# A change to a kernel

A Trainium2 kernel in Tile. Each change is traced through the code before it is run; then its result is given, and at the end why.

## The inputs

From the reference program:

~~~python
D_MODEL = 1024
BATCH = 1
SEQ = 1024
DEPTH = 2
N_MIXERS = 2
EPS = 1e-6
A_EXPAND = 2
A_WIDTH = A_EXPAND * D_MODEL
A_CHUNK = 128
A_HEADS = 16
A_HEAD_DIM = A_WIDTH // A_HEADS
B_GROUPS = ((128, 1), (512, 4), (2048, 16))
B_N_GROUPS = len(B_GROUPS)
B_HEADS = 16
B_HEAD_DIM = 64
B_WIDTH = B_HEADS * B_HEAD_DIM
B_QKV = B_N_GROUPS * 3 * B_WIDTH
B_TOTAL_HEADS = B_N_GROUPS * B_HEADS
REL_BUCKETS = 32
REL_EXACT = 8
REL_MAX_DISTANCE = 1024
N_A_LAYERS = (DEPTH + 1) // 2
N_B_LAYERS = DEPTH // 2
NEG_INF = -1e30
kernel_name = "hybrid_gmlp_dilated_attn_encoder"
_drawn_inputs = setup_inputs
def setup_inputs(seed: int = 0) -> dict:
    key = jax.random.key(seed)
    ks = jax.random.split(key, 16)
    f32 = jnp.float32
    x = jax.random.normal(ks[0], (BATCH, SEQ, D_MODEL), f32)
    norm_pre = 1.0 + 0.1 * jax.random.normal(ks[1], (DEPTH, D_MODEL), f32)
    norm_post = 1.0 + 0.1 * jax.random.normal(ks[2], (DEPTH, D_MODEL), f32)
    a_w_in = jax.random.normal(ks[3], (N_A_LAYERS, D_MODEL, 3 * A_WIDTH), f32) * D_MODEL ** -0.5
    a_w_s = jax.random.normal(ks[4], (N_A_LAYERS, A_HEADS, A_CHUNK, A_CHUNK), f32) * A_CHUNK ** -0.5
    a_b_s = 1.0 + 0.1 * jax.random.normal(ks[5], (N_A_LAYERS, A_HEADS, A_CHUNK), f32)
    a_vnorm_g = 1.0 + 0.1 * jax.random.normal(ks[6], (N_A_LAYERS, A_WIDTH), f32)
    a_vnorm_b = 0.1 * jax.random.normal(ks[7], (N_A_LAYERS, A_WIDTH), f32)
    a_w_out = jax.random.normal(ks[8], (N_A_LAYERS, A_WIDTH, D_MODEL), f32) * A_WIDTH ** -0.5
    b_w_in = jax.random.normal(ks[9], (N_B_LAYERS, D_MODEL, B_QKV + B_WIDTH), f32) * D_MODEL ** -0.5
    b_w_out = jax.random.normal(ks[10], (N_B_LAYERS, B_WIDTH, D_MODEL), f32) * B_WIDTH ** -0.5
    rel_bias = 0.5 * jax.random.normal(ks[11], (REL_BUCKETS, B_TOTAL_HEADS), f32)
    return {"x": x, "norm_pre": norm_pre, "norm_post": norm_post,
            "a_w_in": a_w_in, "a_w_s": a_w_s, "a_b_s": a_b_s,
            "a_vnorm_g": a_vnorm_g, "a_vnorm_b": a_vnorm_b, "a_w_out": a_w_out,
            "b_w_in": b_w_in, "b_w_out": b_w_out, "rel_bias": rel_bias}
def setup_inputs(seed=0):
    import zlib
    import numpy as np
    out = dict(_drawn_inputs(seed))
    spreads = {}
    factors = {}
    for name, (base, spread) in spreads.items():
        noise = np.random.default_rng([zlib.crc32(name.encode()), seed]).standard_normal(out[name].shape)
        drawn = base * np.exp(spread * noise) if base else spread * noise
        out[name] = __import__('jax').numpy.asarray(drawn.astype(out[name].dtype))
    for name, factor in factors.items():
        out[name] = (out[name] * factor).astype(out[name].dtype)
    return out
~~~

## The kernel

This version passes the check below. Parts that the changes do not touch are left out, as marked.

~~~python
import heapq
import math
from contextlib import ExitStack
import numpy as np
import concourse.bass as bass
import concourse.tile as tile
from concourse import mybir
from concourse._compat import with_exitstack
from concourse.masks import make_identity
F32 = mybir.dt.float32
F32R = mybir.dt.float32r
I32 = mybir.dt.int32
AF = mybir.ActivationFunctionType
OP = mybir.AluOpType
S = 1024
D = 1024
W2 = 2048
P = 128
NH = 16
EPS = 1e-6
BIG = 1e30
HALF_W = 64
DIL = (1, 4, 16)
VLEN = (384, 768, 256)
VOFF = (0, 384, 1152)
def t5_bucket(rel):
    half, exact, far = 16, 8, 1024
    n = np.abs(rel)
    nf = np.maximum(n, 1).astype(np.float32)
    large = exact + (np.log(nf / np.float32(exact)) / np.float32(math.log(far / exact))
                     * np.float32(half - exact)).astype(np.int32)
    large = np.minimum(large, half - 1)
    return np.where(rel > 0, half, 0) + np.where(n < exact, n, large)
def bias_selectors():
    sel = np.zeros((33, sum(VLEN)), np.float32)
    def put(col, rel, d, ok):
        if ok and abs(rel) <= HALF_W:
            sel[int(t5_bucket(np.array(rel * d))), col] = 1.0
        else:
            sel[32, col] = 1.0
# ... lines 41 to 49 left out
class Plan:
    def __init__(self):
        self.now = 0.0
        self.heap = []
        self.n = 0
    def at(self, t, f, *a):
        heapq.heappush(self.heap, (t, self.n, f, a))
        self.n += 1
    def after(self, dt, f, *a):
        self.at(self.now + dt, f, *a)
    def step(self):
        t, _, f, a = heapq.heappop(self.heap)
        f(*a)
    def run(self):
        while self.heap and self.heap[0][0] <= self.now:
            self.step()
    def until(self, cond):
        while not cond():
            self.now = max(self.now, self.heap[0][0])
            self.step()
    def drain(self):
        while self.heap:
            self.now = max(self.now, self.heap[0][0])
            self.step()
class Pieces:
    def __init__(self, nc, plan, wpool, nb):
        self.nc, self.plan, self.wpool, self.nb = nc, plan, wpool, nb
        self.specs, self.raws, self.tiles = [], {}, {}
        self.loaded = self.split = self.taken = self.freed = 0
        self.busy = False
    def source(self, rpool, nr):
        self.rpool, self.nr = rpool, nr
    def add(self, kind, fn, ready=None):
        self.specs.append((kind, fn, ready))
    def _load(self):
        kind, fn, _ = self.specs[self.loaded]
        if kind == "dram":
            raw = self.rpool.tile([P, 512], F32, name="raw", tag="raw", bufs=self.nr)
            dst, src = fn(raw)
            self.nc.sync.dma_start(dst, src)
            self.raws[self.loaded] = raw
        self.loaded += 1
    def _split(self):
        kind, fn, ready = self.specs[self.split]
        if ready is not None and not ready():
            self.busy = True
            self.plan.until(ready)
            self.busy = False
        w = self.wpool.tile([P, 2, 512], F32R, name="wt", tag="wt")
        if kind == "dram":
            src, hi, lo = self.raws.pop(self.split), w[:, 0], w[:, 1]
        else:
            src, hi, lo = fn(w)
        self.nc.scalar.activation(hi, src, AF.Copy)
        self.nc.vector.tensor_tensor(lo, src, hi.bitcast(F32), op=OP.subtract)
        self.tiles[self.split] = w
        self.split += 1
    def pump(self):
        while not self.busy:
            if self.loaded < len(self.specs) and len(self.raws) < self.nr:
                self._load()
            elif self.split < self.loaded and self.split < self.freed + self.nb:
                kind, _, ready = self.specs[self.split]
                if kind != "dram" and ready is not None and not ready() and self.split > self.taken:
                    return
                self._split()
            else:
                return
    def take(self):
        while self.split <= self.taken:
            if self.loaded <= self.split:
                self._load()
            self._split()
        w = self.tiles.pop(self.taken)
        self.taken += 1
        return w
    def free(self, n=1):
        self.freed += n
        self.plan.after(0.6, self.pump)
@with_exitstack
def encoder_block(ctx: ExitStack, tc: tile.TileContext, x, norm_pre, norm_post, a_w_in, a_w_s,
# ... lines 131 to 133 left out
    PSUM = bass.MemoryType.PSUM
    DRAM = bass.MemoryType.DRAM
# ... lines 136 to 138 left out
    b_w_in, b_w_out = b_w_in[0], b_w_out[0]
    plan = Plan()
    ctx.enter_context(tc.manual_schedule())
    const = ctx.enter_context(tc.tile_pool(name="const", bufs=1))
    wpool = ctx.enter_context(tc.tile_pool(name="wpool", bufs=8))
    rpool = ctx.enter_context(tc.tile_pool(name="rpool", bufs=1))
    hpool = ctx.enter_context(tc.tile_pool(name="hpool", bufs=1))
    ps = ctx.enter_context(tc.tile_pool(name="ps", bufs=2, space=PSUM))
    dram = ctx.enter_context(tc.tile_pool(name="dram", bufs=1, space=DRAM))
    pc = Pieces(nc, plan, wpool, 8)
    def bank(tag):
        return ps.tile([P, 512], F32, name="ps" + tag, tag=tag)
    def rows(ap, r0, n, c0, c1, step=1):
        cols = ap.shape[-1]
        return bass.AP(tensor=ap.tensor, offset=ap.offset + r0 * cols + c0,
                       ap=[[step * cols, n], [1, c1 - c0]])
    def bcast_row(ap, off, n):
        return bass.AP(tensor=ap.tensor, offset=ap.offset + off, ap=[[0, P], [1, n]])
    def w_rows(w, k0, c0):
        pc.add("dram", lambda raw: (raw, rows(w, k0, P, c0, c0 + 512)))
    def w_cols(w, c0):
        cols = w.shape[-1]
        for k in range(2):
            def fn(raw, k=k):
                src = bass.AP(tensor=w.tensor, offset=w.offset + k * 512 * cols + c0,
                              ap=[[cols, P], [128 * cols, 4], [1, 128]])
                return raw.rearrange("p (k n) -> p k n", k=4), src
            pc.add("dram", fn)
    def mm(o, l, r, start, stop, cost):
        nc.tensor.matmul(o, l, r, start=start, stop=stop)
        plan.now += cost
    def dmm(o, l, r, start, stop):
        mm(o, l, r, start, stop, 0.2157)
        plan.run()
    def bmm(o, l, r, start, stop, n=256):
        mm(o, l, r, start, stop, n * 0.000427)
    def tr(o, i):
        nc.tensor.transpose(o, i, ident)
        plan.now += 0.109
    def act(o, i, f=AF.Copy, **k):
        nc.scalar.activation(o, i, f, **k)
    def tt(o, a, b, op, e=None):
        (e or nc.vector).tensor_tensor(o, a, b, op=op)
    def stt(o, a, s, b, op0, op1):
        nc.vector.scalar_tensor_tensor(o, a, s, b, op0=op0, op1=op1)
    def ts(o, a, s1, op0, s2=None, op1=None):
        if op1 is None:
            nc.vector.tensor_scalar(o, a, s1, None, op0=op0)
        else:
            nc.vector.tensor_scalar(o, a, s1, s2, op0=op0, op1=op1)
    small = ctx.enter_context(tc.tile_pool(name="small", bufs=2))
    def rsqrt(src, n, scale):
        def tmp(nm, dt=F32, bufs=2):
            return small.tile([P, 8], dt, name=nm, bufs=bufs)[:, :n]
        a = tmp("ra")
        ts(a, src, 0.5 * scale, OP.mult, 0.5 * EPS, OP.add)
        i = tmp("ri", I32)
        ts(i, a.bitcast(I32), 1, OP.logical_shift_right)
        y = tmp("ry", I32)
        ts(y, i, -1.0, OP.mult, float(0x5F3759DF - (1 << 22) - (1 << 31)), OP.add)
        y = y.bitcast(F32)
        for it in range(3):
            t = tmp("rt")
            if n == 1:
                stt(t, y, a, y, OP.mult, OP.mult)
            else:
                tt(t, y, y, OP.mult)
                tt(t, t, a, OP.mult)
            z = tmp("rz") if it < 2 else tmp("rs", bufs=4)
            stt(z, t, 1.5, y, OP.subtract, OP.mult)
            y = z
        return y
    ident = const.tile([P, P], F32, name="ident")
    make_identity(nc, ident)
    ones = const.tile([P, P], F32R, name="ones")
    nc.vector.memset(ones.bitcast(F32), 1.0)
    vgb = const.tile([P, 2, NH], F32, name="vgb")
# ... lines 216 to 221 left out
    hTh = hTl = None
    def new_h():
        return (hpool.tile([P, 8, S], F32R, name="hTh", tag="hTh"),
                hpool.tile([P, 8, S], F32R, name="hTl", tag="hTl"))
    def h_transposes(xn, i, half, hi, lo, tag="T"):
        b = bank(tag)
        for k in range(4):
            tr(b[:, 128 * k:128 * k + 128], xn[:, 512 * half + 128 * k:512 * half + 128 * k + 128])
        b3 = b.rearrange("p (k s) -> p k s", k=4)
        dh = hi[:, 4 * half:4 * half + 4, 128 * i:128 * i + 128]
        dl = lo[:, 4 * half:4 * half + 4, 128 * i:128 * i + 128]
        act(dh, b3)
        tt(dl, b3, dh.bitcast(F32), OP.subtract)
    gvs = ExitStack()
    gvp = gvs.enter_context(tc.tile_pool(name="gvp", bufs=1, reuse_waits="tile"))
    gv = gvp.tile([P, 8, W2], F32, name="gv")
    bst = gvp.tile([P, 8, 4, 6], F32, name="bst")
    mv = gvp.tile([P, 8, 2], F32, name="mv")
    hTh, hTl = new_h()
    prep = ExitStack()
    pp = prep.enter_context(tc.tile_pool(name="prep", bufs=1, side="right", reuse_waits="tile"))
    gpre = pp.tile([P, D], F32, name="gpre")
    xss = pp.tile([P, 8], F32, name="xss")
    pc.source(pp, 8)
    xt = [gv[:, i, D:2 * D] for i in range(8)]
    def x_load(i):
        nc.sync.dma_start(xt[i], rows(x, 128 * i, P, 0, D))
    def x_square(i):
        act(gv[:, i, 0:D], xt[i], AF.Square, accum_out=xss[:, i:i + 1])
    def x_norm(i, n):
        r = rsqrt(xss[:, i:i + n], n, 1.0 / D)
        for k in range(n):
            stt(xt[i + k], xt[i + k], r[:, k:k + 1], gpre, OP.mult, OP.mult)
# ... lines 255 to 265 left out
    def v_evac(b, i, c):
        o = gv[:, i, 512 * c:512 * c + 512]
        act(o, b, AF.Gelu_apprx_tanh)
        nc.vector.bn_stats(bst[:, i, c, :], o)
# ... lines 270 to 297 left out
    bp = bvs.enter_context(tc.tile_pool(name="bp", bufs=1, side="right", reuse_waits="tile"))
    vec = dram.tile([NH, sum(VLEN)], F32, name="vec")
    toep = [dram.tile([NH, P, n], F32, name=f"toep{g}") for g, n in enumerate(VLEN)]
    tab = bp.tile([33, 3 * NH], F32, name="tab")
    selt = bp.tile([33, sum(VLEN)], F32, name="selt")
    vect = bp.tile([NH, sum(VLEN)], F32, name="vect")
    nc.gpsimd.dma_start(selt, sel)
    nc.vector.memset(tab, BIG)
    tab0 = bp.tile([32, 3 * NH], F32, name="tab0")
    nc.gpsimd.dma_start(tab0, rel_bias)
    ts(tab[0:32], tab0, -1.0, OP.mult)
    def bias_vec(k):
        g, c0, n = ((0, 0, 384), (1, 384, 384), (1, 768, 384), (2, 1152, 256))[k]
        b = bank("D")
        nc.tensor.matmul(b[:NH, :n], tab[:, NH * g:NH * g + NH], selt[:, c0:c0 + n], start=True,
                         stop=True)
        plan.now += 0.7
        act(vect[:, c0:c0 + n], b[:NH, :n])
# ... lines 316 to 318 left out
    def toep_fill(g, h):
        nc.sync.dma_start(toep[g][h:h + 4],
                            vec[h:h + 4, VOFF[g]:VOFF[g] + VLEN[g]].unsqueeze(1).to_broadcast(
                                [4, P, VLEN[g]]))
# ... lines 323 to 326 left out
        bs = [bank(t) for t in ("S", "T", "O", "S", "T", "O", "D", "D")]
# ... lines 328 to 339 left out
    sp = sps.enter_context(tc.tile_pool(name="sp", bufs=2, side="right", reuse_waits="tile"))
    vrow = sp.tile([2 * NH, P], F32, name="vrow", bufs=1)
    nc.sync.dma_start(vrow[0:NH], a_vnorm_g.rearrange("o (h d) -> (o h) d", h=NH))
    nc.sync.dma_start(vrow[NH:2 * NH], a_vnorm_b.rearrange("o (h d) -> (o h) d", h=NH))
    def vgb_tr():
        b = bank("T")
        nc.tensor.transpose(b[:, :2 * NH], vrow, ident[:2 * NH, :2 * NH])
        act(vgb.rearrange("p a h -> p (a h)"), b[:, :2 * NH])
    plan.after(2.0, vgb_tr)
    lnr = {}
    def ln_stats():
        for i in range(8):
            nc.vector.bn_aggr(mv[:, i, :], bst[:, i].rearrange("p c k -> p (c k)"))
        lnr["r"] = rsqrt(mv[:, :, 1], 8, 1.0)
    def ln_apply(i):
        ts(gv[:, i, :], gv[:, i, :], mv[:, i, 0:1], OP.subtract, lnr["r"][:, i:i + 1], OP.mult)
    ln_stats()
    for i in range(8):
        plan.after(3.0 + 2.2 * i, ln_apply, i)
    def dense(hh_evac, halves=(0, 1), w=None):
        own = w is None
        if own:
            w = (pc.take(), pc.take())
        for hh in halves:
            b = bank("D")
            for k in range(8):
                c = slice(128 * (k % 4), 128 * (k % 4) + 128)
                s = slice(512 * hh, 512 * hh + 512)
                wk = w[k // 4]
                dmm(b, wk[:, 0, c], hTh[:, k, s], k == 0, False)
                dmm(b, wk[:, 0, c], hTl[:, k, s], False, False)
                dmm(b, wk[:, 1, c], hTh[:, k, s], False, k == 7)
            hh_evac(b, hh)
        if own:
            pc.free(2)
    done_a = set()
    def spatial(h, ug, t0, dt):
        vs, sg, T = {}, {}, {}
        hc = slice(128 * h, 128 * h + 128)
        def ws_load():
            T["w"] = sp.tile([P, P], F32, name="wsr")
            nc.sync.dma_start(T["w"], a_w_s[h])
            T["b"] = sp.tile([P, P], F32, name="bsr")
            nc.sync.dma_start(T["b"], bcast_row(a_b_s, h * P, P))
        def ws_tr():
            b = bank("T")
            tr(b[:, :128], T["w"])
            T["wt"] = sp.tile([P, 2, P], F32R, name="wst")
            act(T["wt"][:, 0], b[:, :128])
            tt(T["wt"][:, 1], b[:, :128], T["wt"][:, 0].bitcast(F32), OP.subtract)
        def ws_sum():
            b = bank("T")
            bmm(b[:, :256], ones, T["wt"].rearrange("p a q -> p (a q)"), True, True)
            T["t2"] = sp.tile([P, P], F32, name="t2")
            stt(T["t2"], b[:, :128], vgb[:, 1, h:h + 1], T["b"], OP.mult, OP.add)
            stt(T["t2"], b[:, 128:256], vgb[:, 1, h:h + 1], T["t2"], OP.mult, OP.add)
        def v_split(e):
            if e == 0:
                vs["v"] = sp.tile([P, 2, 8, P], F32R, name="vs", bufs=1)
                act(vs["v"][:, 0], gv[:, :, hc])
            else:
                tt(vs["v"][:, 1], gv[:, :, hc], vs["v"][:, 0].bitcast(F32), OP.subtract)
        def mix(cc):
            b = bank("S")
            for k in range(2):
                c = 2 * cc + k
                bmm(b[:, 256 * k:256 * k + 256], vs["v"][:, 0, c], T["wt"].rearrange("p a q -> p (a q)"),
                    True, False)
                bmm(b[:, 256 * k:256 * k + 256], vs["v"][:, 1, c], T["wt"].rearrange("p a q -> p (a q)"),
                    False, True)
            g = sp.tile([P, 2, P], F32, name="sg")
            b4 = b.rearrange("p (c a q) -> p c a q", c=2, a=2)
            t2 = T["t2"][:, None, :].to_broadcast([P, 2, P])
            stt(g, b4[:, :, 0], vgb[:, 0, h:h + 1], t2, OP.mult, OP.add)
            stt(g, b4[:, :, 1], vgb[:, 0, h:h + 1], g, OP.mult, OP.add)
            tt(gv[:, 2 * cc:2 * cc + 2, hc], g,
               ug[:, 256 * cc:256 * cc + 256].rearrange("p (c q) -> p c q", c=2), OP.mult)
            if cc == 3:
                done_a.add(h)
# ... lines 419 to 425 left out
    for h in range(NH):
        u = sp.tile([P, S], F32, name="us")
        g = sp.tile([P, S], F32, name="gs")
# ... lines 429 to 433 left out
        spatial(h, u, plan.now + 0.5, 3.0)
    def out_pieces(sh, ch, kts, ysrc, w):
        for kt in kts:
            ysrc(kt, sh)
            w_rows(w, 128 * kt, 512 * ch)
    def out_group(kts, tiles, tags, evac):
        bs = [bank(t) for t in tags]
        n = len(kts)
        for q, kt in enumerate(kts):
            yp = pc.take()
            wp = pc.take()
            for i, t in enumerate(tiles):
                c = slice(128 * t, 128 * t + 128)
                dmm(bs[i], yp[:, 0, c], wp[:, 0], q == 0, False)
                dmm(bs[i], yp[:, 0, c], wp[:, 1], False, False)
                dmm(bs[i], yp[:, 1, c], wp[:, 0], False, q == n - 1)
                if q == n - 1:
                    evac(bs[i], t)
            pc.free(2)
    def y_a(kt, sh):
        def fn(w):
            v = gv[:, :, 128 * kt:128 * kt + 128].rearrange("p c (b t) -> p t c b", t=8)
            d = w.rearrange("p a (t c b) -> p a t c b", t=4, c=8)
            return v[:, 4 * sh:4 * sh + 4], d[:, 0], d[:, 1]
        pc.add("sbuf", fn, lambda: kt in done_a)
    ORDER = [(0, 0, (0, 1, 2, 3)), (0, 1, (0, 1, 2, 3)), (1, 0, (0, 1, 2, 3)), (1, 1, (0, 1)),
             (1, 1, (2, 3))]
    TAGS = [("D", "D", "O", "O"), ("S", "S", "T", "T"), ("D", "D", "O", "O"), ("S", "S"), ("D", "D")]
    for sh, ch, _ in ORDER:
        out_pieces(sh, ch, range(NH), y_a, a_w_out)
    x1d = dram.tile([8, P, D], F32, name="x1d")
    hnew = {}
    chs = ExitStack()
    cp = {}
    def post(layer, sh, t, g_post, g_pre):
        T = {}
        i = 4 * sh + t
        y, ss = cp["y", i], cp["ss", i]
        def load():
            T["x"] = cp["pool"].tile([P, D], F32, name="xr")
            if layer == 0:
                nc.sync.dma_start(T["x"], rows(x, i, P, 0, D, 8))
            else:
                nc.sync.dma_start(T["x"], x1d[i])
        def norm():
            s = small.tile([P, 1], F32, name="sss")
            tt(s, ss[:, 0:1], ss[:, 1:2], OP.add)
            T["r"] = rsqrt(s, 1, 1.0 / D)
            stt(y, y, T["r"], g_post, OP.mult, OP.mult)
        def resid():
            tt(y, y, T["x"], OP.add)
            if layer == 1:
                nc.sync.dma_start(rows(out, i, P, 0, D, 8), y)
                return
            nc.sync.dma_start(x1d[i], y)
            T["s2"] = small.tile([P, 1], F32, name="ss2")
            act(T["x"], y, AF.Square, accum_out=T["s2"])
        def norm2():
            r = rsqrt(T["s2"], 1, 1.0 / D)
            stt(T["x"], y, r, g_pre, OP.mult, OP.mult)
        t0 = plan.now
        load()
        plan.at(t0 + 0.5, norm)
        plan.at(t0 + 3.0, resid)
        if layer == 0:
            plan.at(t0 + 6.0, norm2)
            for half in range(2):
                plan.at(t0 + 9.5 + half, lambda half=half: h_transposes(
                    T["x"], i, half, hnew["h"], hnew["l"]))
            plan.at(t0 + 10.6, lambda: cp.__setitem__("n", cp["n"] + 1))
    def out_evac(b, sh, ch, t, layer, gaps):
        i = 4 * sh + t
        if ch == 0:
            cp["y", i] = cp["pool"].tile([P, D], F32, name="yo", bufs=4)
            cp["ss", i] = cp["pool"].tile([P, 2], F32, name="yss", bufs=8)
        act(cp["y", i][:, 512 * ch:512 * ch + 512], b)
        junk = cp["pool"].tile([P, 512], F32, name="junk", bufs=1)
        act(junk, b, AF.Square, accum_out=cp["ss", i][:, ch:ch + 1])
        if ch == 1:
            plan.after(gaps * t, post, layer, sh, t, cp["gp"], cp["gq"])
    out_a_started = False
    for (sh, ch, tiles), tags in zip(ORDER, TAGS):
        if not out_a_started:
            out_a_started = True
            def open_chain():
                sps.close()
                cp["pool"] = chs.enter_context(tc.tile_pool(name="cp", bufs=2, side="right",
                                                            reuse_waits="tile"))
                cp["gp"] = cp["pool"].tile([P, D], F32, name="gp", bufs=1)
                nc.sync.dma_start(cp["gp"], bcast_row(norm_post, 0, D))
                cp["gq"] = cp["pool"].tile([P, D], F32, name="gq", bufs=1)
                nc.sync.dma_start(cp["gq"], bcast_row(norm_pre, D, D))
                cp["n"] = 0
                hnew["h"], hnew["l"] = new_h()
            plan.after(25.0, lambda: (plan.until(lambda: len(done_a) == NH), open_chain()))
        if (sh, ch) == (1, 0):
            pass
        out_group(range(NH), tiles, tags,
                  lambda b, t: out_evac(b, sh, ch, t, 0, 6.0 if sh == 0 else 0.5))
    if stop == "A":
        plan.drain()
        t = cp["pool"].tile([P, D], F32, name="xr")
        for i in range(8):
            nc.sync.dma_start(t, x1d[i])
            nc.sync.dma_start(rows(out, i, P, 0, D, 8), t)
        chs.close()
# ... lines 540 to 542 left out
    hTh, hTl = hnew["h"], hnew["l"]
    NP = NH // 2
    for p in range(NP):
        for g in range(3):
            for part in (2, 0, 1):
                w_cols(b_w_in, 3072 * g + 1024 * part + 128 * p)
        w_cols(b_w_in, 9216 + 128 * p)
    b1s = ExitStack()
    b1 = b1s.enter_context(tc.tile_pool(name="b1", bufs=2, reuse_waits="tile"))
    sc1 = [dram.tile([32, P], F32, name=f"sc1_{p}") for p in range(NP)]
    sc2 = [dram.tile([48, P], F32, name=f"sc2_{p}") for p in range(NP)]
    yd = [dram.tile([P, S], F32, name=f"yd_{p}") for p in range(NP)]
    B2 = {}
    merged = [False] * NP
    class Unit:
        pass
    def nat(ap):
        return ap.rearrange("p (t j) -> p j t", t=4)
    def place(u, T, r0, r1, hh):
        if u.g == 0:
            return T[r0:r1].rearrange("p (j t) -> p j t", t=8)[:, :, 4 * hh:4 * hh + 4]
        return T[r0:r1, 512 * hh:512 * hh + 512]
    def source(u, b, r0, r1):
        return nat(b[r0:r1]) if u.g == 0 else b[r0:r1]
    def v_part(u):
        def evac(b, hh):
            if hh == 0:
                u.vt = b1.tile([P, S], F32, name="vt", tag="qs", bufs=3)
            if u.g == 0:
                o = u.vt.rearrange("p (j t) -> p j t", t=8)[:, :, 4 * hh:4 * hh + 4]
                i = nat(b)
                act(o[:, 8:128], i[:, 0:120])
                act(o[:, 0:8], i[:, 120:128])
            else:
                act(u.vt[:, 512 * hh:512 * hh + 512], b)
            if hh == 1:
                plan.after(1.0, v_tr, u, 0)
                plan.after(2.0, v_tr, u, 1)
        return evac
    def v_tr(u, k):
        if k == 0:
            if u.prev is not None and u.prev.prev is not None:
                plan.until(lambda: u.prev.prev.pv_left == 0)
            u.vs = b1.tile([P, 8, 2, 2, 64], F32R, name="vs2")
# ... lines 587 to 591 left out
        hi = u.vs[:, 4 * k:4 * k + 4, :, 0, :]
        act(hi, b4)
        tt(u.vs[:, 4 * k:4 * k + 4, :, 1, :], b4, hi.bitcast(F32), OP.subtract)
    def q_part(u):
        def evac(b, hh):
            if hh == 0:
                if u.prev is not None:
                    plan.until(lambda: u.prev.qk_left[0] == 0)
                u.q = [b1.tile([P, S], F32R, name="qs", bufs=3) for _ in range(2)]
            for a in range(2):
                r = 64 * a
                hi = place(u, u.q[a], r, r + 64, hh)
                act(hi, source(u, b, r, r + 64), scale=-0.125)
                stt(place(u, u.q[a], 64 - r, 128 - r, hh), source(u, b, r, r + 64), -0.125,
                    hi.bitcast(F32), OP.mult, OP.subtract)
        return evac
    def k_part(u):
        def evac(b, hh):
            if hh == 0:
                if u.prev is not None:
                    plan.until(lambda: u.prev.qk_left[0] == 0)
                u.k = [b1.tile([P, 2, S], F32R, name="ks", bufs=3) for _ in range(2)]
            for a in range(2):
                r, o = 64 * a, 64 - 64 * a
                hi = place(u, u.k[a][:, 0], r, r + 64, hh)
                lo = place(u, u.k[a][:, 1], r, r + 64, hh)
                act(hi, source(u, b, r, r + 64))
                tt(lo, source(u, b, r, r + 64), hi.bitcast(F32), OP.subtract)
                for e in range(2 if u.g == 2 else 1):
                    nc.gpsimd.tensor_scalar(place(u, u.k[a][:, e], o, o + 64, hh),
                                            (hi, lo)[e].bitcast(F32), 1.0, None, op0=OP.mult)
        return evac
    def bias_load(u):
        u.bias = B2["p"].tile([P, 2, 384], F32, name="bias")
        T = toep[u.g]
        L = VLEN[u.g]
        for a in range(2):
            off = T.offset + (2 * u.p + a) * P * L + 127
            if u.g == 1:
                nc.sync.dma_start(u.bias[:, a].rearrange("p (d j) -> p d j", d=3),
                                  bass.AP(tensor=T.tensor, offset=off, ap=[[L - 1, P], [256, 3], [1, 128]]))
            else:
                n = 256 if u.g == 0 else 128
                nc.sync.dma_start(u.bias[:, a, :n],
                                  bass.AP(tensor=T.tensor, offset=off, ap=[[L - 1, P], [1, n]]))
    def scores(u, o, bias, x, mn):
        nc.vector.tensor_tensor_reduce(out=x, in0=o, in1=bias, op0=OP.add, op1=OP.min, scale=1.0,
                                       scalar=3.0e38, accum_out=mn)
    def attend(u, a, n, t0):
        r0 = 64 * a
        rs = slice(r0, r0 + 64)
        T = {}
# ... lines 644 to 646 left out
        tiles = [n, n + 4] if g == 1 else [2 * n, 2 * n + 1]
        lo = [64 if g == 0 and t == 0 else 0 for t in tiles]
        hi = [128 if g == 2 else 192 if g == 0 and t == 7 else 256 for t in tiles]
        def col(kind, t):
            c = 16 * kind + 8 * a + t
            return st[:, c:c + 1]
        def res(ap):
            return ap.rearrange("p (b r j) -> p b r j", b=2, r=4)[:, :, n, :]
# ... lines 655 to 671 left out
        def smax():
            x = T["x"] = pool.tile([P, 2, 256], F32, name="xs")
# ... lines 674 to 677 left out
            for i, t in enumerate(tiles):
# ... lines 679 to 689 left out
                nc.vector.tensor_tensor_reduce(out=o, in0=s_, in1=bi, op0=OP.add, op1=OP.min, scale=1.0,
                                               scalar=3.0e38, accum_out=col(0, t))
        def ex(i):
            v = T["x"][:, i, lo[i]:hi[i]]
            act(v, v, AF.Exp, bias=col(0, tiles[i]), scale=-1.0, accum_out=col(1, tiles[i]))
        def trs():
            b = T["t"] = bank("T")
            x = T["x"]
            for k in range(2 if g == 2 else 4):
                if g == 0:
                    i = x[:, k // 2, 128 * (k % 2):128 * (k % 2) + 128]
                elif g == 1:
                    i = x[:, k % 2, 128 * (k // 2):128 * (k // 2) + 128]
                else:
                    i = x[:, k, 0:128]
                tr(b[:, 128 * k:128 * k + 128], i)
        def ph():
            T["p"] = pool.tile([P, 1024], F32R, name="pt")
            if g == 1:
                v = T["p"].rearrange("p (a q) -> p a q", a=2)
                b = T["t"]
            else:
                m = 4 if g == 0 else 2
                v = T["p"][:, :256 * m].rearrange("p (k a q) -> p a k q", k=m, a=2)
                b = T["t"][:, :128 * m].rearrange("p (k q) -> p k q", k=m)
            act(v[:, 0], b)
            T["ph"], T["pl"], T["tb"] = v[:, 0], v[:, 1], b
        def pl():
            tt(T["pl"], T["tb"], T["ph"].bitcast(F32), OP.subtract)
        def pv():
            b = T["o"] = bank("O")
            pt = T["p"]
# ... lines 722 to 737 left out
        def o1():
            if u.o is None:
                if u.p > 0 and g > 0:
                    plan.until(lambda: merged[u.p - 1])
                if u.p > 1:
                    plan.until(lambda: merged[u.p - 2])
                u.o = pool.tile([P, S], F32, name=f"o{g}", bufs=2 if g == 0 else 1)
            w = 256 if g == 1 else 512
            T["m"] = pool.tile([P, 512], F32, name="tm")
            act(T["m"][rs, :w], T["o"][64 - r0:128 - r0, :w])
        def o2():
            b, m = T["o"], T["m"]
            if g == 1:
                tt(res(u.o[rs]), b[rs, :256].rearrange("p (b j) -> p b j", b=2),
                   m[rs, :256].rearrange("p (b j) -> p b j", b=2), OP.add)
                u.o_left -= 1
            else:
                tt(m[rs], b[rs], m[rs], OP.add)
        def o3():
            if g == 0:
                m = T["m"][rs].rearrange("p (i a b t) -> p a i t b", i=2, a=2, t=8)
                o = u.o.rearrange("p (t j b) -> p j t b", t=8, j=8)[rs, 2 * n:2 * n + 2]
            else:
                m = T["m"][rs].rearrange("p (i a q) -> p a i q", i=2, a=2)
                o = u.o[rs, 256 * n:256 * n + 256].rearrange("p (i q) -> p i q", i=2)
            nc.gpsimd.tensor_tensor(o, m[:, 0], m[:, 1], op=OP.add)
            u.o_left -= 1
        plan.at(t0, qk)
        plan.at(t0 + 0.5, smax)
        plan.at(t0 + 1.6, ex, 0)
        plan.at(t0 + 1.8, ex, 1)
        plan.at(t0 + 5.0, trs)
        plan.at(t0 + 5.4, ph)
        plan.at(t0 + 6.0, pl)
        plan.at(t0 + 8.5, pv)
        plan.at(t0 + 9.0, o1)
        plan.at(t0 + 9.6, o2)
        if g != 1:
            plan.at(t0 + 10.5, o3)
        return t0 + 11.0
    def stats_out(u):
        b = bank("T")
        nc.tensor.transpose(b[:32, :128], u.st1, ident)
        t = B2["p"].tile([32, P], F32, name="s1")
        act(t, b[:32, :128])
        nc.sync.dma_start(sc1[u.p], t)
        s = sc1[u.p]
        nc.sync.dma_start(u.st2[:, 0].rearrange("p (k t) -> p k t", k=4),
                          bass.AP(tensor=s.tensor, offset=s.offset, ap=[[8, P], [1024, 4], [1, 8]]))
    def weights(u):
        st = u.st2.rearrange("p g (k c) -> p g k c", k=2)
        pool = B2["p"]
        T = {}
        def w1():
            m = pool.tile([P, 16], F32, name="mn")
            tt(m, st[:, 0, 0], st[:, 1, 0], OP.min)
            tt(m, m, st[:, 2, 0], OP.min)
            e = T["e"] = pool.tile([P, 3, 16], F32, name="ew")
            tt(e, m[:, None, :].to_broadcast([P, 3, 16]), st[:, :, 0], OP.subtract)
        def w2():
            e = T["e"]
            act(e, e, AF.Exp)
        def w3():
            e = T["e"]
            w = pool.tile([P, 3, 16], F32, name="ww")
            tt(w, e, st[:, :, 1], OP.mult)
            d = pool.tile([P, 16], F32, name="dw")
            tt(d, w[:, 0], w[:, 1], OP.add)
            tt(d, d, w[:, 2], OP.add)
            nc.vector.reciprocal(d, d)
            tt(e, e, d[:, None, :].to_broadcast([P, 3, 16]), OP.mult)
        def w4():
            b = bank("T")
            nc.tensor.transpose(b[:48, :128], T["e"].rearrange("p g c -> p (g c)"), ident)
            t = pool.tile([48, P], F32, name="s2")
            act(t, b[:48, :128])
            nc.sync.dma_start(sc2[u.p], t)
        def cb(k):
            c = T["c", k] = pool.tile([P, 3, 256], F32, name="cb")
            s = sc2[u.p]
            for a in range(2):
                nc.sync.dma_start(c[64 * a:64 * a + 64],
                                  bass.AP(tensor=s.tensor, offset=s.offset + 1024 * a + 256 * k,
                                          ap=[[0, 64], [2048, 3], [1, 256]]))
        def mix(k):
            c = T["c", k]
            o = [o_[:, 256 * k:256 * k + 256] for o_ in u.os]
            nc.gpsimd.tensor_tensor(o[2], o[2], c[:, 2], op=OP.mult)
            tt(o[0], o[0], c[:, 0], OP.mult)
            tt(o[1], o[1], c[:, 1], OP.mult)
            tt(o[0], o[0], o[1], OP.add)
            tt(o[0], o[0], o[2], OP.add)
            tt(o[0], o[0], u.sg[:, 256 * k:256 * k + 256], OP.mult)
            nc.sync.dma_start(yd[u.p][:, 256 * k:256 * k + 256], o[0])
            if k == 3:
                merged[u.p] = True
        t0 = plan.now
        plan.at(t0 + 0.5, w1)
        plan.at(t0 + 1.8, w2)
        plan.at(t0 + 2.5, w3)
# ... lines 838 to 841 left out
    state = {"u": None, "st": None, "sg": None}
    def new_unit(p, g):
        u = Unit()
        u.p, u.g, u.prev = p, g, state["u"]
        if u.prev is not None and u.prev.prev is not None:
            u.prev.prev.prev = None
        u.o, u.qk_left = None, [4, 4]
        u.pv_left = u.o_left = sum(u.qk_left)
        state["u"] = u
        return u
    def start(u, length):
        if u.g == 0:
            state["st"] = (B2["p"].tile([P, 32], F32, name="st1"),
                           B2["p"].tile([P, 3, 32], F32, name="st2"))
            state["units"] = []
        u.st1, u.st2 = state["st"]
        state["units"].append(u)
        us = state["units"]
        t0 = plan.now + 3.0
        for n in range(8):
            end = attend(u, n // 4, n % 4, t0 + length / 8 * n)
        if u.g == 0:
            plan.at(end, lambda: (plan.until(lambda: u.o_left == 0), stats_out(u)))
        if u.g == 2:
            def fin():
                plan.until(lambda: all(v.o_left == 0 for v in us))
                u.os = [v.o for v in us]
                weights(u)
            plan.at(end, fin)
    def gate_part(p):
        def evac(b, hh):
            if hh == 0:
                if p > 0:
                    plan.until(lambda: merged[p - 1])
                state["sg"] = B2["p"].tile([P, S], F32, name="sgate", bufs=1)
            act(state["sg"][:, 512 * hh:512 * hh + 512], b, AF.Silu)
        return evac
    def open_b2():
        chs.close()
        st = ExitStack()
        B2["s"] = st
        B2["p"] = st.enter_context(tc.tile_pool(name="b2", bufs=2, side="right", reuse_waits="tile"))
    for p in range(NP):
        for g in range(3):
            u = new_unit(p, g)
            parts = (v_part(u), q_part(u), k_part(u))
            if p == 0 and g == 0:
                w = [pc.take() for _ in range(6)]
                for hh in range(2):
                    if hh == 1:
                        plan.until(lambda: cp["n"] == 8)
                    for e in range(3):
                        dense(parts[e], (hh,), w[2 * e:2 * e + 2])
                pc.free(6)
                plan.drain()
                open_b2()
                bias_load(u)
                start(u, 33.0)
                continue
            bias_load(u)
            for e in range(3):
                dense(parts[e])
            if g < 2:
                start(u, 33.0)
            else:
                start(u, 38.0)
                u.sg = None
                dense(gate_part(p))
                u.sg = state["sg"]
    plan.drain()
    B2["s"].close()
    b1s.close()
    def y_b(kt, sh):
        pc.add("dram", lambda raw: (raw, yd[kt][:, 512 * sh:512 * sh + 512]))
    for sh, ch, _ in ORDER:
        out_pieces(sh, ch, range(NP), y_b, b_w_out)
    fs = ExitStack()
    cp["pool"] = fs.enter_context(tc.tile_pool(name="fin", bufs=2, side="right", reuse_waits="tile"))
    cp["gp"] = cp["pool"].tile([P, D], F32, name="gp", bufs=1)
    nc.sync.dma_start(cp["gp"], bcast_row(norm_post, D, D))
    cp["gq"] = None
    for (sh, ch, tiles), tags in zip(ORDER, TAGS):
        out_group(range(NP), tiles, tags, lambda b, t: out_evac(b, sh, ch, t, 1, 0.5))
    plan.drain()
    fs.close()
_INS = ['x', 'norm_pre', 'norm_post', 'a_w_in', 'a_w_s', 'a_b_s', 'a_vnorm_g', 'a_vnorm_b', 'a_w_out',
        'b_w_in', 'b_w_out', 'rel_bias']
_OUTS = [((1, S, D), 'float32')]
def kernel(**inputs):
# ... lines 931 to 937 left out
    for name, a in feed.items():
        arrays[f"in_{name}_dram"] = a
        args.append(nc.dram_tensor(f"in_{name}_dram", a.shape, mybir.dt.from_np(a.dtype),
                                   kind="ExternalInput").ap())
    for i, (shape, dtype) in enumerate(_OUTS):
        dt = mybir.dt.from_np(np.dtype(dtype))
        args.append(nc.dram_tensor(f"out_{i}_dram", shape, dt, kind="ExternalOutput").ap())
# ... lines 945 to 949 left out
~~~

## The check

Each version is built for the chip and then run in the instruction-level simulator with its race detector on. The run must end, and the outputs must be finite and agree with the reference within bounds. A version can fail by a data race, a semaphore race, a deadlock, NaN or inf, wrong values, a read of memory that it has not written, or a refusal by the build. The simulator fills memory that was never written with NaN and refuses most reads of bytes that still belong to an earlier tile. Tile gives a tile its slot at its first write; tiles of one tag take their slots in the order in which the code first writes them, while other ready work may be reordered; a deadlock over slots is found when the kernel is built.

## Change 1, to the kernel above

~~~diff
--- before.py
+++ after.py
@@ -72,19 +72,19 @@
             self.now = max(self.now, self.heap[0][0])
             self.step()
 class Pieces:
-    def __init__(self, nc, plan, wpool, nb):
-        self.nc, self.plan, self.wpool, self.nb = nc, plan, wpool, nb
+    def __init__(self, nc, plan, alloc, nb, width=512):
+        self.nc, self.plan, self.alloc, self.nb, self.width = nc, plan, alloc, nb, width
         self.specs, self.raws, self.tiles = [], {}, {}
         self.loaded = self.split = self.taken = self.freed = 0
         self.busy = False
     def source(self, rpool, nr):
-        self.rpool, self.nr = rpool, nr
+        self.rpool, self.nr, self.rb = rpool, nr, nr
     def add(self, kind, fn, ready=None):
         self.specs.append((kind, fn, ready))
     def _load(self):
         kind, fn, _ = self.specs[self.loaded]
         if kind == "dram":
-            raw = self.rpool.tile([P, 512], F32, name="raw", tag="raw", bufs=self.nr)
+            raw = self.rpool.tile([P, 512], F32, name="raw", tag="raw", bufs=self.rb)[:, :self.width]
             dst, src = fn(raw)
             self.nc.sync.dma_start(dst, src)
             self.raws[self.loaded] = raw
@@ -95,7 +95,7 @@
             self.busy = True
             self.plan.until(ready)
             self.busy = False
-        w = self.wpool.tile([P, 2, 512], F32R, name="wt", tag="wt")
+        w = self.alloc()
         if kind == "dram":
             src, hi, lo = self.raws.pop(self.split), w[:, 0], w[:, 1]
         else:
@@ -145,7 +145,7 @@
     hpool = ctx.enter_context(tc.tile_pool(name="hpool", bufs=1))
     ps = ctx.enter_context(tc.tile_pool(name="ps", bufs=2, space=PSUM))
     dram = ctx.enter_context(tc.tile_pool(name="dram", bufs=1, space=DRAM))
-    pc = Pieces(nc, plan, wpool, 8)
+    pc = Pieces(nc, plan, lambda: wpool.tile([P, 2, 512], F32R, name="wt"), 8)
     def bank(tag):
         return ps.tile([P, 512], F32, name="ps" + tag, tag=tag)
     def rows(ap, r0, n, c0, c1, step=1):
@@ -465,52 +465,56 @@
     hnew = {}
     chs = ExitStack()
     cp = {}
-    def post(layer, sh, t, g_post, g_pre):
+    def post(sh, t, dt):
         T = {}
         i = 4 * sh + t
         y, ss = cp["y", i], cp["ss", i]
+        fast = i > 5
         def load():
-            T["x"] = cp["pool"].tile([P, D], F32, name="xr")
-            if layer == 0:
-                nc.sync.dma_start(T["x"], rows(x, i, P, 0, D, 8))
+            T["x"] = cp["pool"].tile([P, D], F32, name="xr", bufs=3)
+            nc.sync.dma_start(T["x"], rows(x, i, P, 0, D, 8))
+        def scale(o, v, ssq, g, k):
+            if k == 0:
+                T["r"] = rsqrt(ssq, 1, 1.0 / D)
+            elif fast:
+                if k == 1:
+                    stt(o, v, T["r"], g, OP.mult, OP.mult)
+            elif k == 1:
+                act(o, v, scale=T["r"])
             else:
-                nc.sync.dma_start(T["x"], x1d[i])
-        def norm():
-            s = small.tile([P, 1], F32, name="sss")
-            tt(s, ss[:, 0:1], ss[:, 1:2], OP.add)
-            T["r"] = rsqrt(s, 1, 1.0 / D)
-            stt(y, y, T["r"], g_post, OP.mult, OP.mult)
+                tt(o, o, g, OP.mult, nc.gpsimd)
+        def total():
+            T["s"] = small.tile([P, 1], F32, name="sss")
+            tt(T["s"], ss[:, 0:1], ss[:, 1:2], OP.add)
         def resid():
-            tt(y, y, T["x"], OP.add)
-            if layer == 1:
-                nc.sync.dma_start(rows(out, i, P, 0, D, 8), y)
-                return
+            tt(y, y, T["x"], OP.add, nc.vector if fast else nc.gpsimd)
             nc.sync.dma_start(x1d[i], y)
-            T["s2"] = small.tile([P, 1], F32, name="ss2")
-            act(T["x"], y, AF.Square, accum_out=T["s2"])
-        def norm2():
-            r = rsqrt(T["s2"], 1, 1.0 / D)
-            stt(T["x"], y, r, g_pre, OP.mult, OP.mult)
-        t0 = plan.now
-        load()
-        plan.at(t0 + 0.5, norm)
-        plan.at(t0 + 3.0, resid)
-        if layer == 0:
-            plan.at(t0 + 6.0, norm2)
-            for half in range(2):
-                plan.at(t0 + 9.5 + half, lambda half=half: h_transposes(
-                    T["x"], i, half, hnew["h"], hnew["l"]))
-            plan.at(t0 + 10.6, lambda: cp.__setitem__("n", cp["n"] + 1))
-    def out_evac(b, sh, ch, t, layer, gaps):
+        def square():
+            T["s"] = small.tile([P, 1], F32, name="ss2")
+            act(T["x"], y, AF.Square, accum_out=T["s"])
+        def norm1(k):
+            scale(y, y, T["s"], cp["gp"], k)
+        def norm2(k):
+            scale(T["x"], y, T["s"], cp["gq"], k)
+        def tr_(half):
+            h_transposes(T["x"], i, half, hnew["h"], hnew["l"])
+            cp["n"] += half
+        steps = ((load, 4.0, 0.0), (total, 1.0, 0.1), (lambda: norm1(0), 1.2, 0.2),
+                 (lambda: norm1(1), 4.0, 0.3), (lambda: norm1(2), 5.3, 0.4), (resid, 8.0, 2.5),
+                 (square, 11.0, 5.0), (lambda: norm2(0), 12.5, 6.2), (lambda: norm2(1), 15.0, 8.0),
+                 (lambda: norm2(2), 16.3, 8.1), (lambda: tr_(0), 21.0, 11.0), (lambda: tr_(1), 22.0, 11.8))
+        t0 = plan.now + dt
+        for f, slow, quick in steps:
+            plan.at(t0 + (quick if fast else slow), f)
+    def out_evac(b, sh, ch, t, gaps):
         i = 4 * sh + t
         if ch == 0:
             cp["y", i] = cp["pool"].tile([P, D], F32, name="yo", bufs=4)
             cp["ss", i] = cp["pool"].tile([P, 2], F32, name="yss", bufs=8)
         act(cp["y", i][:, 512 * ch:512 * ch + 512], b)
-        junk = cp["pool"].tile([P, 512], F32, name="junk", bufs=1)
-        act(junk, b, AF.Square, accum_out=cp["ss", i][:, ch:ch + 1])
+        act(b, b, AF.Square, accum_out=cp["ss", i][:, ch:ch + 1])
         if ch == 1:
-            plan.after(gaps * t, post, layer, sh, t, cp["gp"], cp["gq"])
+            post(sh, t, gaps * t)
     out_a_started = False
     for (sh, ch, tiles), tags in zip(ORDER, TAGS):
         if not out_a_started:
@@ -529,7 +533,7 @@
         if (sh, ch) == (1, 0):
             pass
         out_group(range(NH), tiles, tags,
-                  lambda b, t: out_evac(b, sh, ch, t, 0, 6.0 if sh == 0 else 0.5))
+                  lambda b, t: out_evac(b, sh, ch, t, 6.0 if sh == 0 else 0.5))
     if stop == "A":
         plan.drain()
         t = cp["pool"].tile([P, D], F32, name="xr")
@@ -546,7 +550,10 @@
         for g in range(3):
             for part in (2, 0, 1):
                 w_cols(b_w_in, 3072 * g + 1024 * part + 128 * p)
-        w_cols(b_w_in, 9216 + 128 * p)
+            if (p, g) == (0, 0) or (p > 0 and g == 2):
+                w_cols(b_w_in, 9216 + 128 * p)
+    for k in range(8):
+        w_rows(b_w_out, 128 * k, 0)
     b1s = ExitStack()
     b1 = b1s.enter_context(tc.tile_pool(name="b1", bufs=2, reuse_waits="tile"))
     sc1 = [dram.tile([32, P], F32, name=f"sc1_{p}") for p in range(NP)]
@@ -554,6 +561,7 @@
     yd = [dram.tile([P, S], F32, name=f"yd_{p}") for p in range(NP)]
     B2 = {}
     merged = [False] * NP
+    fin = {}
     class Unit:
         pass
     def nat(ap):
@@ -764,17 +772,17 @@
             u.o_left -= 1
         plan.at(t0, qk)
         plan.at(t0 + 0.5, smax)
-        plan.at(t0 + 1.6, ex, 0)
-        plan.at(t0 + 1.8, ex, 1)
-        plan.at(t0 + 5.0, trs)
-        plan.at(t0 + 5.4, ph)
-        plan.at(t0 + 6.0, pl)
-        plan.at(t0 + 8.5, pv)
-        plan.at(t0 + 9.0, o1)
-        plan.at(t0 + 9.6, o2)
+        plan.at(t0 + 1.8, ex, 0)
+        plan.at(t0 + 2.2, ex, 1)
+        plan.at(t0 + 6.0, trs)
+        plan.at(t0 + 6.4, ph)
+        plan.at(t0 + 7.1, pl)
+        plan.at(t0 + 11.0, pv)
+        plan.at(t0 + 11.5, o1)
+        plan.at(t0 + 12.2, o2)
         if g != 1:
-            plan.at(t0 + 10.5, o3)
-        return t0 + 11.0
+            plan.at(t0 + 13.0, o3)
+        return t0 + 13.5
     def stats_out(u):
         b = bank("T")
         nc.tensor.transpose(b[:32, :128], u.st1, ident)
@@ -822,13 +830,22 @@
         def mix(k):
             c = T["c", k]
             o = [o_[:, 256 * k:256 * k + 256] for o_ in u.os]
+            last = u.p == NP - 1
+            e = nc.vector if last else nc.gpsimd
             nc.gpsimd.tensor_tensor(o[2], o[2], c[:, 2], op=OP.mult)
-            tt(o[0], o[0], c[:, 0], OP.mult)
+            tt(o[0], o[0], c[:, 0], OP.mult, e)
             tt(o[1], o[1], c[:, 1], OP.mult)
-            tt(o[0], o[0], o[1], OP.add)
-            tt(o[0], o[0], o[2], OP.add)
+            tt(o[0], o[0], o[1], OP.add, e)
+            tt(o[0], o[0], o[2], OP.add, e)
             tt(o[0], o[0], u.sg[:, 256 * k:256 * k + 256], OP.mult)
-            nc.sync.dma_start(yd[u.p][:, 256 * k:256 * k + 256], o[0])
+            if last:
+                if k == 0:
+                    fin["y"] = b1.tile([P, 2, S], F32R, name="y7", tag="ks", bufs=3)
+                hi = fin["y"][:, 0, 256 * k:256 * k + 256]
+                act(hi, o[0])
+                tt(fin["y"][:, 1, 256 * k:256 * k + 256], o[0], hi.bitcast(F32), OP.subtract)
+            else:
+                nc.sync.dma_start(yd[u.p][:, 256 * k:256 * k + 256], o[0])
             if k == 3:
                 merged[u.p] = True
         t0 = plan.now
@@ -873,7 +890,7 @@
             if hh == 0:
                 if p > 0:
                     plan.until(lambda: merged[p - 1])
-                state["sg"] = B2["p"].tile([P, S], F32, name="sgate", bufs=1)
+                state["sg"] = b1.tile([P, S], F32, name="sgate", bufs=1)
             act(state["sg"][:, 512 * hh:512 * hh + 512], b, AF.Silu)
         return evac
     def open_b2():
@@ -886,13 +903,14 @@
             u = new_unit(p, g)
             parts = (v_part(u), q_part(u), k_part(u))
             if p == 0 and g == 0:
-                w = [pc.take() for _ in range(6)]
+                parts += (gate_part(0),)
+                w = [pc.take() for _ in range(8)]
                 for hh in range(2):
                     if hh == 1:
                         plan.until(lambda: cp["n"] == 8)
-                    for e in range(3):
+                    for e in range(4):
                         dense(parts[e], (hh,), w[2 * e:2 * e + 2])
-                pc.free(6)
+                pc.free(8)
                 plan.drain()
                 open_b2()
                 bias_load(u)
@@ -903,27 +921,90 @@
                 dense(parts[e])
             if g < 2:
                 start(u, 33.0)
-            else:
-                start(u, 38.0)
-                u.sg = None
+                continue
+            start(u, 33.0 if p == 0 else 38.0 if p < NP - 1 else 24.0)
+            if p > 0:
                 dense(gate_part(p))
-                u.sg = state["sg"]
+            u.sg = state["sg"]
+    plan.until(lambda: u.prev.pv_left == 0)
+    ysl = b1.tile([P, 4, 2, 256], F32R, name="ysl", tag="vs2")
+    yn = [0]
+    def yslot():
+        yn[0] += 1
+        return ysl[:, (yn[0] - 1) % 4]
+    py = Pieces(nc, plan, yslot, 4, 256)
+    py.source(rpool, 3)
+    for tp in (0, 1, 2, 3, 0, 1, 2, 3):
+        for kt in range(NP - 1):
+            py.add("dram", lambda raw, kt=kt, tp=tp: (raw, yd[kt][:, 256 * tp:256 * tp + 256]))
+    w0 = [pc.take() for _ in range(8)]
+    w1 = hpool.tile([P, 8, 2, 512], F32R, name="w1", tag="hTh")
+    y8 = hpool.tile([P, 8, D], F32, name="y8", tag="hTl")
+    py.nr = 2
+    py.pump()
+    def w1_load(kt):
+        raw = rpool.tile([P, 512], F32, name="raw", tag="raw", bufs=3)
+        nc.sync.dma_start(raw, rows(b_w_out, 128 * kt, P, 512, 1024))
+        plan.after(4.0, w1_split, kt, raw)
+    def w1_split(kt, raw):
+        act(w1[:, kt, 0], raw)
+        tt(w1[:, kt, 1], raw, w1[:, kt, 0].bitcast(F32), OP.subtract)
+    for kt in range(8):
+        plan.after(4.0 + 5.0 * kt, w1_load, kt)
+    def y_mm(bs, ts_, y, c0, w, first, last):
+        for i, t in enumerate(ts_):
+            c = slice(128 * t - c0, 128 * t - c0 + 128)
+            dmm(bs[i], y[:, 0, c], w[:, 0], first, False)
+            dmm(bs[i], y[:, 0, c], w[:, 1], False, False)
+            dmm(bs[i], y[:, 1, c], w[:, 0], False, last)
+    def y_group(tp, w, last):
+        bs = [bank("D"), bank("D")]
+        for kt in range(NP - 1):
+            y = py.take()
+            y_mm(bs, (2 * tp, 2 * tp + 1), y, 256 * tp, w(kt), kt == 0, last and kt == NP - 2)
+            py.free()
+        return bs
+    for tp in range(4):
+        bs = y_group(tp, lambda kt: w0[kt], True)
+        for i in range(2):
+            act(y8[:, 2 * tp + i, 0:512], bs[i])
+    plan.until(lambda: merged[NP - 1])
+    gp = b1.tile([P, D], F32, name="gp2", tag="qs", bufs=3)
+    nc.sync.dma_start(gp, bcast_row(norm_post, D, D))
+    xr, ssy = {}, {}
+    def x1_load(t):
+        xr[t] = b1.tile([P, D], F32, name="xr2", tag="qs", bufs=3)
+        nc.sync.dma_start(xr[t], x1d[t])
+    def final(t):
+        y = y8[:, t]
+        s_ = small.tile([P, 1], F32, name="sss")
+        tt(s_, ssy[t][:, 0:1], ssy[t][:, 1:2], OP.add)
+        r = rsqrt(s_, 1, 1.0 / D)
+        for h in range(2):
+            c = slice(512 * h, 512 * h + 512)
+            stt(y[:, c], y[:, c], r, gp[:, c], OP.mult, OP.mult)
+            tt(y[:, c], y[:, c], xr[t][:, c], OP.add)
+            nc.sync.dma_start(rows(out, t, P, 512 * h, 512 * h + 512, 8), y[:, c])
+    x1_load(0)
+    x1_load(1)
+    for tp in range(4):
+        tl = (2 * tp, 2 * tp + 1)
+        bs = y_group(tp, lambda kt: w1[:, kt], False)
+        y_mm(bs, tl, fin["y"], 0, w1[:, 7], False, True)
+        b0 = [bank("S"), bank("S")]
+        y_mm(b0, tl, fin["y"], 0, w0[7], True, True)
+        for i, t in enumerate(tl):
+            ssy[t] = small.tile([P, 2], F32, name="ssy", bufs=4)
+            act(y8[:, t, 512:1024], bs[i])
+            act(bs[i], bs[i], AF.Square, accum_out=ssy[t][:, 1:2])
+            tt(y8[:, t, 0:512], b0[i], y8[:, t, 0:512], OP.add)
+            act(b0[i], y8[:, t, 0:512], AF.Square, accum_out=ssy[t][:, 0:1])
+            final(t)
+            if t + 2 < 8:
+                x1_load(t + 2)
     plan.drain()
     B2["s"].close()
     b1s.close()
-    def y_b(kt, sh):
-        pc.add("dram", lambda raw: (raw, yd[kt][:, 512 * sh:512 * sh + 512]))
-    for sh, ch, _ in ORDER:
-        out_pieces(sh, ch, range(NP), y_b, b_w_out)
-    fs = ExitStack()
-    cp["pool"] = fs.enter_context(tc.tile_pool(name="fin", bufs=2, side="right", reuse_waits="tile"))
-    cp["gp"] = cp["pool"].tile([P, D], F32, name="gp", bufs=1)
-    nc.sync.dma_start(cp["gp"], bcast_row(norm_post, D, D))
-    cp["gq"] = None
-    for (sh, ch, tiles), tags in zip(ORDER, TAGS):
-        out_group(range(NP), tiles, tags, lambda b, t: out_evac(b, sh, ch, t, 1, 0.5))
-    plan.drain()
-    fs.close()
 _INS = ['x', 'norm_pre', 'norm_post', 'a_w_in', 'a_w_s', 'a_b_s', 'a_vnorm_g', 'a_vnorm_b', 'a_w_out',
         'b_w_in', 'b_w_out', 'rel_bias']
 _OUTS = [((1, S, D), 'float32')]
~~~

### Trace

**Step 1. Inventory.**
- `Pieces`: the tile comes from `alloc`, raws are sliced to `width`, `rb` is separated from `nr`.
- `post`: twelve timed steps, `xr` at 3 buffers, some work moved to GpSimd. `junk` is gone, and the square goes in place into the PSUM bank.
- Weight order: gate 0 moves to (0,0), and eight `b_w_out` pieces are appended.
- `attend`: later offsets. `mix`: engines swapped, and the last pair goes to `y7` (tag `ks`).
- `sgate` moves from `b2` to `b1`. The first dense group holds 8 pieces.
- New tail: `ysl` (tag `vs2`), `w1` (tag `hTh`), `y8` (tag `hTl`), `gp2`/`xr2` (tag `qs`), `ssy`. The `fin` pool is gone.

**Step 2. Pieces.** Is the slice legal for the old users? With width 512, `[:, :512]` is the whole tile and `w_cols` still rearranges it to 4 by 128. With width 256, `raw` is [P,256], `w[:, 0]` of `ysl[:, i]` is [P,256] and the yd source is [P,256]. The shapes agree.

**Step 3. `post`, slots of `xr`.** Could a load ask for a slot whose last read is emitted later? For sh 0, tile t has its t0 at B + 0.65t + 6t. Tile 3 loads at B+23.9, and tile 0's `tr_(1)` is at B+22. For sh 1, tile 4 has t0 = E, and tile 5 has E+1.15. Tiles 6 and 7 are evacuated near E+20.7 and E+21.4, so they load near E+21.7 and E+22.9. Tile 7 is the fourth and needs tile 4's slot, last read at E+22. That is closed by 0.9.

**Step 4. `yo` and scalars.** `yo` has 4 slots. Tile 3's last reader, `norm2(1)`, is at B+34.9, and the (1,0) group writes its first new `yo` near B+41. `sss` is written at 1.0 and read at 1.2, and `ss2` at 11 and 12.5. `rs` lives from 1.2 to 4.0 and from 12.5 to 15, and neighbours 1.15 apart need two of its four slots. All hold.

**Step 5. Operands of `post`.** The GpSimd calls take `y`, `x` and the gains, all SBUF. `act(o, v, scale=T["r"])` passes a [P,1] operand, which the Trainium skill (ScalarE: Activation LUTs) allows for scale. `act(b, b, AF.Square, ...)` writes fp32 to PSUM after the copy on the same strict FIFO engine. The PSUM page allows 4-byte ScalarE writes, and tracked accesses supply the waits. `cp["n"] += half` adds 0 then 1 per tile, total 8, as the wait expects.

**Step 6. h halves.** The first dense half reads tiles 0 to 3. Tile 3's last transpose is at B+42, while groups (1,0) and (1,1) take 83 µs of plan time. The second half waits for `cp["n"] == 8`.

**Step 7. Piece order.** (0,0) queues v, q, k, gate: 8 pieces, 8 takes, 8 slots. `split < freed + 8` stops a ninth. (0,1) and (0,2) take six each with no gate; for p>0, gate follows g 2, matching `dense(gate_part(p))`. Eight output pieces then fill `wpool` as `w0`. The order matches.

**Step 8. `sgate`.** `gate_part(0)` runs before `open_b2`, and `b1` is already open. The single slot is rewritten after `merged[p - 1]`. `u.sg` is assigned at most 10.4 µs after `start`, long before any `mix`.

**Step 9. `attend` offsets.** Spacing is 4.125. `xs` of n is read by `trs` at 6.0, and n+2 writes at 8.75; at length 24 it writes at 6.5. `pt` is read at 11.0, and n+2 writes at 14.65, or 12.4 at length 24. Across units, n=6 has `trs` at start+33.75, and the next unit's first `smax` is at start+34.5. Does `v_tr` come too early for its `vs2` slot? It falls near 11.4 after the previous start, while the older unit's last `pv` is near 11.9. The line `plan.until(lambda: u.prev.prev.pv_left == 0)` closes it.

**Step 10. Nested waits.** If `o1` had to wait for `merged[p-1]`, its own `o2` could run first. For length 38, the last attend ends at start+49.75, and g 1 of the next pair reaches `o1` near start+87. The offsets in `weights` are partly left out; about 37 µs remain for them.

**Step 11. `mix`.** GpSimd operands are SBUF. For p=7, k=0 allocates `y7` in `ks`, 8 KiB as before, when all `qk` are done. Four k values cover 1024 columns, hi and lo, before `merged[7]`. The inner `def fin()` is local to `start`, so `mix` sees the dictionary.

**Step 12. Space.** `sgate` moves between coexisting pools, net zero. At the chain: 32768 wpool, 65536 hpool, 6144 rpool, 66368 gvp, 37120 cp, 1152 const, 704 small, giving 209792 of about 208 KiB. In attention: 32768 + 65536 + 6144 + b1 57344 (12288 qs, 24576 ks, 16384 vs2, 4096 sgate) + b2 49152 + 1152 + 704 = 212800. This just fits, with `ssy` adding 128. Some lines are left out, so a small risk stays open.

**Step 13. Tail buffers.** `ysl` follows the wait for g 1's `pv`, so one of the two `vs2` slots is free. Piece j uses part j mod 4. Piece 4 is split only once `freed` is 1, after piece 0's matmuls. `w1` and `y8` replace h tiles whose last readers, gate 7's dense, are already emitted; both are 32 KiB.

**Step 14. Raw slots.** The `raw` tag has 3: py holds at most 2 (`py.nr = 2`), and `w1_load` holds one for 4 µs every 5. The sum is 3.

**Step 15. Is `w1` written before it is read?** Split kt is at T+8+5kt, so kt 6 is at T+38 and kt 7 at T+43. The first pass is 4·7·6·0.2157 = 36.2. The second pass reads kt 6 at T+44 and kt 7 at T+45.3 at the earliest, and `plan.until(merged[NP-1])` delays it further. kt 0 is split at 8.

**Step 16. `yd`.** Kt 6 is loaded after gate 7, which waited for `merged[6]`. Tile tracks the DRAM dependency, which the DMA page requires, since queue order is no completion order. Pair 7 comes from `y7`.

**Step 17. Accumulation.** Bank D starts at kt 0; in the second pass `last` is False and pair 7 stops it. Bank S takes pair 7 alone, start then stop, and the y8 partial is added by VectorE with one PSUM input. Every group has its own bank, so no start clears another's bits.

**Step 18. Final rows.** `gp2` plus two `xr2` fill `qs`, and load t+2 follows `final(t)`. Tile t spans columns 128t and writes token 8p+t, as before. `ssy` is summed from both halves before `y` is scaled.

**Step 19. Weighing.** No fault was found. The riskiest new access is the read of `w1[:, 7]`, closed by `plan.after(4.0 + 5.0 * kt, w1_load, kt)` against the pass length and the `merged` wait. The residue is the thin space margin and the offsets left out. The forecast is a pass.

Verdict before the run: it passes the check (chance of passing: 80 in 100).

### Result

The version passed the check.

## Why change 1 passed

A near version was refused by the build:

~~~text
AssertionError: In a pool, same tags must have the same bufs, align_bytes and offset, but bufs 2 != 3 or align_bytes 32 != 32 or offset None != None for raw
  line 1027, in kernel: encoder_block(tc, *args)
  line 944, in encoder_block: py.pump()
  line 110, in pump: self._load()
  line 87, in _load: raw = self.rpool.tile([P, 512], F32, name="raw", tag="raw", bufs=self.nr)[:, :self.width]
~~~

From that version to this one:

~~~diff
--- before.py
+++ after.py
@@ -79,5 +79,5 @@
         self.busy = False
     def source(self, rpool, nr):
-        self.rpool, self.nr = rpool, nr
+        self.rpool, self.nr, self.rb = rpool, nr, nr
     def add(self, kind, fn, ready=None):
         self.specs.append((kind, fn, ready))
@@ -85,5 +85,5 @@
         kind, fn, _ = self.specs[self.loaded]
         if kind == "dram":
-            raw = self.rpool.tile([P, 512], F32, name="raw", tag="raw", bufs=self.nr)[:, :self.width]
+            raw = self.rpool.tile([P, 512], F32, name="raw", tag="raw", bufs=self.rb)[:, :self.width]
             dst, src = fn(raw)
             self.nc.sync.dma_start(dst, src)
~~~

The easiest place to break was the `raw` tag of `rpool`. The tail limits its own prefetch with `py.nr = 2`, so that two `py` raws and one raw from `w1_load` share three slots. `w1_load` asks for the same tag with `bufs=3`.

In the near version `_load` passed `bufs=self.nr`, so the lowered limit also changed the declared size. The first `py.pump()` asked for 2 where the tag already had 3, and the build stopped with "bufs 2 != 3 ... for raw".

In this version `source` records `self.rb` once, and `_load` passes `bufs=self.rb`. `py.source(rpool, 3)` therefore keeps 3 in every request, while `len(self.raws) < self.nr` still holds the prefetch to 2. The deciding rule comes from the message: tiles of one tag in a pool must have equal `bufs`, `align_bytes` and `offset`.

In the kernel before the change the printed code never altered `nr` apart from a `source` call, so `bufs=self.nr` stayed constant within a pool.

The other close places hold by the printed order. The split of `w1[:, 7]` is planned at T+43, and its first read comes at T+45.3 or later. `ysl` waits for `u.prev.pv_left == 0`. The simulator pass does not settle behaviour on a chip.

The trace in hindsight. The forecast was right. Step 14 came nearest: it counted 2 + 1 raws in three slots. Neither it nor step 2 compared the `bufs` arguments of the tag, so the rule in the near version's message was never tested; step 1 only listed that "`rb` is separated from `nr`".

Step 12 is false in "with `ssy` adding 128": the 704 bytes of `small` already contain it (320 + 128 + 64 + 64 + 128).

Step 8 is false in "at most 10.4 µs": that is the cost of the gate's own 48 matmuls. The `plan.run()` calls between them also run `trs` and other steps that raise `plan.now`, and `gate_part` may wait for `merged[p - 1]`, so 10.4 is a lower bound for p>0. Its conclusion stands, because `mix` comes only after the last `attend` of the unit.

These counts recompute: 209792, 212800, 36.2, T+44 and T+45.3. Step 10 rested on the left-out offsets in `weights`, and step 12 kept a doubt over the left-out lines. The result settles both doubts for the build and the simulator: the space fits and no `o2` ran before its own `o1`.

To carry over. When a change lowers a prefetch limit at run time, check whether the same variable is also passed as `bufs`, and compare the `bufs` of every request for that tag in that pool, including those written outside the class.
